# A change to a kernel

A Trainium2 kernel in Tile for eight cores. Each change is traced through the code before it is run; then its result is given, and at the end why.

## The inputs

From the reference program:

~~~python
D_MODEL = 1024
BATCH = 1
SEQ = 512
DEPTH = 1
HGRN_HEADS = 8
HGRN_DK = 128
HGRN_DV = 128
HGRN_WIDTH = HGRN_HEADS * HGRN_DK
HGRN_CHUNK = 64
CONV_CH = D_MODEL // 2
CONV_WIDTH = 31
N_EXPERTS = 16
N_GROUPS = 4
EXPERTS_PER_GROUP = N_EXPERTS // N_GROUPS
TOP_K = 2
EXPERT_FF = 512
IN_COLS = 4 * HGRN_WIDTH + 2 * CONV_CH + 2 * D_MODEL
EPS = 1e-6
kernel_name = "hgrn2_conformer_gated_moe_adaln"
_drawn_inputs = setup_float32
def setup_float32(seed: int = 0) -> dict:
    key = jax.random.key(0)
    ks = jax.random.split(key, 24)
    f32 = jnp.float32
    def nrm(k, shape, scale):
        return jax.random.normal(k, shape, f32) * scale
    H_DV = HGRN_HEADS * HGRN_DV
    return {
        "x": nrm(ks[0], (BATCH, SEQ, D_MODEL), 1.0),
        "c": nrm(ks[1], (BATCH, D_MODEL), 1.0),
        "w_ada": nrm(ks[2], (DEPTH, D_MODEL, 6 * D_MODEL), 0.5 * D_MODEL ** -0.5),
        "b_ada": nrm(ks[3], (DEPTH, 6 * D_MODEL), 0.02),
        "norm_mix_g": 1.0 + nrm(ks[4], (DEPTH, D_MODEL), 0.02),
        "w_in": nrm(ks[5], (DEPTH, D_MODEL, IN_COLS), D_MODEL ** -0.5),
        "hgrn_lb_logits": nrm(ks[6], (DEPTH, HGRN_WIDTH), 0.5),
        "hgrn_onorm_g": 1.0 + nrm(ks[7], (DEPTH, HGRN_HEADS, HGRN_DV), 0.02),
        "w_o_hgrn": nrm(ks[8], (DEPTH, H_DV, D_MODEL), H_DV ** -0.5),
        "conv_w": nrm(ks[9], (DEPTH, CONV_WIDTH, CONV_CH), CONV_WIDTH ** -0.5),
        "conv_b": nrm(ks[10], (DEPTH, CONV_CH), 0.02),
        "conv_ln_g": 1.0 + nrm(ks[11], (DEPTH, CONV_CH), 0.02),
        "conv_ln_b": nrm(ks[12], (DEPTH, CONV_CH), 0.02),
        "w_o_conv": nrm(ks[13], (DEPTH, CONV_CH, D_MODEL), CONV_CH ** -0.5),
        "w_out": nrm(ks[14], (DEPTH, D_MODEL, D_MODEL), D_MODEL ** -0.5),
        "norm_ffn_g": 1.0 + nrm(ks[15], (DEPTH, D_MODEL), 0.02),
        "w_router": nrm(ks[16], (D_MODEL, N_EXPERTS), D_MODEL ** -0.5),
        "router_bias": nrm(ks[17], (N_EXPERTS,), 0.01),
        "w_gate_e": nrm(ks[18], (DEPTH, N_EXPERTS, D_MODEL, EXPERT_FF), D_MODEL ** -0.5),
        "w_up_e": nrm(ks[19], (DEPTH, N_EXPERTS, D_MODEL, EXPERT_FF), D_MODEL ** -0.5),
        "w_down_e": nrm(ks[20], (DEPTH, N_EXPERTS, EXPERT_FF, D_MODEL), EXPERT_FF ** -0.5),
        "final_norm_g": 1.0 + nrm(ks[21], (D_MODEL,), 0.02),
    }
def setup_float32(seed=0):
    import zlib
    import numpy as np
    out = dict(_drawn_inputs(seed))
    spreads = {}
    factors = {'norm_mix_g': 4.899,
     'hgrn_onorm_g': 22.958,
     'conv_b': 34.136,
     'conv_ln_g': 51.424,
     'conv_ln_b': 64.0,
     'final_norm_g': 7.608,
     'norm_ffn_g': 8.0,
     'router_bias': 8.0}
    for name, (base, spread) in spreads.items():
        noise = np.random.default_rng([zlib.crc32(name.encode()), seed]).standard_normal(out[name].shape)
        drawn = base * np.exp(spread * noise) if base else spread * noise
        out[name] = __import__('jax').numpy.asarray(drawn.astype(out[name].dtype))
    for name, factor in factors.items():
        out[name] = (out[name] * factor).astype(out[name].dtype)
    return out
def setup_inputs():
    return {k: jnp.asarray(v).astype(jnp.bfloat16) for k, v in setup_float32(0).items()}
~~~

## The kernel

This version passes the check below. Parts that the changes do not touch are left out, as marked.

~~~python
import numpy as np
from concourse import mybir
import concourse.bass as bass
BF = mybir.dt.bfloat16
F16 = mybir.dt.float16
F32 = mybir.dt.float32
FR = mybir.dt.float32r
AF = mybir.ActivationFunctionType
OP = mybir.AluOpType
AX = mybir.AxisListType
GROUPS = [list(range(8))]
EPS = 1e-6
def input_shard_spec():
    a8 = ("core_a", "core_b", "hbm")
    return {
        "w_gate_e": (None, a8, None, None),
        "w_up_e": (None, a8, None, None),
        "w_down_e": (None, a8, None, None),
    }
def _consts():
    u = np.arange(128)[:, None]
    t = np.arange(128)[None, :]
    mats = [(u == t)]
# ... lines 24 to 33 left out
    id2 = (u % 64) == np.arange(64)[None, :]
    mats = np.concatenate(mats, 1)
    masks = np.concatenate(masks, 1)
    return mats.astype(np.float16), masks.astype(np.float16), id2.astype(np.float16)
def kernel(tc, ins, outs):
    ET = mybir.EngineType
    sb_cm = tc.sbuf_pool(name="sb", bufs=1)
    wk2_cm = tc.sbuf_pool(name="wk2", bufs=2)
    ps_cm = tc.psum_pool(name="ps", bufs=1)
    with sb_cm as sb, wk2_cm as wk2, ps_cm as ps:
        with tc.manual_schedule(engines={ET.PE, ET.Activation, ET.DVE, ET.SP, ET.Pool}):
            _body(tc, ins, outs, sb, wk2, ps)
def _body(tc, ins, outs, sb, wk2, ps):
    nc = tc.nc
    V, A, G, PE, SP = nc.vector, nc.scalar, nc.gpsimd, nc.tensor, nc.sync
    out = outs[0]
    mats_np, masks_np, id2_np = _consts()
    mats_d = nc.inline_tensor(mats_np, name="c_mats")
    masks_d = nc.inline_tensor(masks_np, name="c_masks")
    id2_d = nc.inline_tensor(id2_np, name="c_id2")
    NB = {"F": 3, "D": 2, "S": 2, "O": 1}
    def bank(tag, dtype=F32, shape=(128, 512)):
        return ps.tile(list(shape), dtype, name="bank" + tag, tag="bank" + tag, bufs=NB[tag])
    bulk = []
    def ld(o, i, paced=True, depth=2):
        ins_ = SP.dma_start(out=o, in_=i)
        if paced:
            if len(bulk) >= depth:
                tc.add_manual_dep(ins_.ins, bulk[-depth].ins.name,
                                  mybir.DependencyInfo(mybir.DependencyClass.Sync, mybir.DependencyReason.DATA),
                                  reason="pace")
            bulk.append(ins_)
        return ins_
    win, w_ada, x = ins["w_in"], ins["w_ada"], ins["x"]
    xt = sb.tile([128, 4, 1024], BF, name="xt")
    for j in range(2):
        A.dma_start(out=xt[:, j], in_=x[0, j * 128 : (j + 1) * 128, :])
    crow = sb.tile([16, 128], BF, name="crow")
    SP.dma_start(out=crow[0:8, :], in_=ins["c"][0].rearrange("(k f) -> k f", f=128))
    SP.dma_start(out=crow[8:16, :], in_=ins["norm_mix_g"][0].rearrange("(k f) -> k f", f=128))
    pid = SP.partition_id()
    bada1 = sb.tile([1, 256], BF, name="bada1")
    SP.dma_start(out=bada1[:], in_=ins["b_ada"][0:1, bass.ds(pid * 256, 256)])
    wada1 = sb.tile([128, 8, 256], BF, name="wada1")
    SP.dma_start(out=wada1[:], in_=w_ada[0, :, bass.ds(pid * 256, 256)].rearrange("(k p) c -> p k c", p=128))
    W = sb.tile([128, 8, 7, 128], BF, name="W")
    def ldw(slot, col, n=128, off=0, **kw):
        ld(W[:, :, slot, off : off + n],
           win[0, :, bass.ds(pid * n + col, n)].rearrange("(k p) c -> p k c", p=128), **kw)
    for j in range(2, 4):
        SP.dma_start(out=xt[:, j], in_=x[0, j * 128 : (j + 1) * 128, :])
    rows = sb.tile([32, 128], BF, name="rows")
    rowon = sb.tile([1, 128], BF, name="rowon")
    rows2 = sb.tile([33, 128], BF, name="rows2")
    G.memset(rows2[:], 0.0)
    rows3 = sb.tile([16, 64], BF, name="rows3")
    mats = sb.tile([128, 10, 128], F16, name="mats")
    masks = sb.tile([128, 576], F16, name="masks")
    id2 = sb.tile([128, 64], F16, name="id2")
    ldw(0, 1024)
    ldw(1, 2048)
    ldw(2, 0)
    ld(mats[:], mats_d[:, :].rearrange("p (m t) -> p m t", t=128))
    ldw(6, 4096, 64)
    ldw(6, 4608, 64, 64)
    for dup in range(2):
        SP.dma_start(out=rows2[0:31, dup * 64 : dup * 64 + 64], in_=ins["conv_w"][0, :, bass.ds(pid * 64, 64)])
    SP.dma_start(out=rows2[32:33, 0:64], in_=ins["conv_b"][0:1, bass.ds(pid * 64, 64)])
    SP.dma_start(out=rows2[32:33, 64:128], in_=ins["conv_b"][0:1, bass.ds(pid * 64, 64)])
    SP.dma_start(out=id2[:], in_=id2_d[:, :])
    ld(masks[:], masks_d[:, :])
    ldw(3, 3072)
    SP.dma_start(out=rowon[:], in_=ins["hgrn_onorm_g"][0, bass.ds(pid, 1), :])
    SP.dma_start(out=rows3[0:8, :], in_=ins["conv_ln_g"][0].rearrange("(k f) -> k f", f=64))
    SP.dma_start(out=rows3[8:16, :], in_=ins["conv_ln_b"][0].rearrange("(k f) -> k f", f=64))
    ldw(4, 5120)
    ldw(5, 6144)
    bada2 = sb.tile([1, 512], BF, name="bada2")
    SP.dma_start(out=bada2[:], in_=ins["b_ada"][0:1, bass.ds(pid * 512 + 2048, 512)])
    SP.dma_start(out=rows[0:8, :], in_=ins["norm_ffn_g"][0].rearrange("(k f) -> k f", f=128))
    SP.dma_start(out=rows[8:16, :], in_=ins["final_norm_g"].rearrange("(k f) -> k f", f=128))
    wada2 = sb.tile([128, 8, 512], BF, name="wada2")
    for h in range(2):
        ld(wada2[:, h * 4 : h * 4 + 4], w_ada[0, h * 512 : h * 512 + 512, bass.ds(pid * 512 + 2048, 512)].rearrange("(k p) c -> p k c", p=128))
    A.preload_act_table_set("natural_log_exp_and_others")
    onesb = sb.tile([128, 128], BF, name="onesb")
    V.memset(onesb[:], 1.0)
    eps_t = sb.tile([128, 2], F32, name="eps_t")
    V.memset(eps_t[:, 0:1], EPS)
    V.memset(eps_t[:, 1:2], 512 * EPS)
    ones = sb.tile([128, 128], F16, name="ones")
    V.memset(ones[:], 1.0)
    identb_t = sb.tile([128, 128], BF, name="identb")
    G.affine_select(identb_t[:], onesb[:], pattern=[[-1, 128]], compare_op=OP.is_equal, fill=0.0, base=0, channel_multiplier=1)
    identb = identb_t[:]
    ident_t = sb.tile([128, 128], F16, name="ident")
    G.affine_select(ident_t[:], ones[:], pattern=[[-1, 128]], compare_op=OP.is_equal, fill=0.0, base=0, channel_multiplier=1)
    ident = ident_t[:]
    U = sb.tile([128, 544], F16, name="U")
    G.memset(U[:], 0.0)
    onem = sb.tile([64, 64], FR, name="onem")
    G.memset(onem[:].bitcast(F32), -1.0 / 512)
    pr = bank("F", BF, (128, 16))
    PE.transpose(pr[:], crow[:], identb[0:16, 0:16])
    ce = sb.tile([128, 8], F32, name="ce")
    A.activation(ce[:], pr[:, 0:8], AF.Exp, scale=-1.0)
    V.tensor_scalar_add(ce[:], ce[:], 1.0)
    V.reciprocal(ce[:], ce[:])
    cact = sb.tile([128, 8], F16, name="cact")
    V.tensor_tensor(cact[:], pr[:, 0:8], ce[:], OP.mult)
    gmix = sb.tile([128, 8], F32, name="gmix")
    V.tensor_copy(gmix[:], pr[:, 8:16])
    def matvec(wt, btile, n):
        p = bank("F", F32, (128, n))
        for j in range(n):
            for k in range(8):
                PE.matmul(p[:, j : j + 1], lhsT=wt[:, k, j * 128 : (j + 1) * 128], rhs=cact[:, k : k + 1],
                          start=(k == 0), stop=False)
            PE.matmul(p[:, j : j + 1], lhsT=btile[0:1, j * 128 : (j + 1) * 128], rhs=ones[0:1, 0:1],
                      start=False, stop=True)
        return p
    m1s = sb.tile([128, 2], F32, name="m1s")
    m1 = sb.tile([128, 8, 2], F32, name="m1")
    m2 = sb.tile([128, 8, 4], F32, name="m2")
    uo = sb.tile([64, 8, 64], FR, name="uo")
    oo = sb.tile([128, 8, 64], F16, name="oo")
    gates = sb.tile([128, 2, 8, 64], F32, name="gates")
    c1_cm = tc.collective(replica_groups=GROUPS, shared_outs=[m1[:], uo[:], oo[:], gates[:], m2[:]], sems=6)
    c1 = c1_cm.__enter__()
    c1n = [0]
    def xchg(dst, src, **how):
        r = c1.sems[c1n[0]]
        c1n[0] += 1
        inc = c1.remote_dma_broadcast_einops(dst, src, remote_sem=r, **how)
        c1.wait_inc(r, inc, acquire=[dst])
    ss = sb.tile([128, 4], F32, name="ss")
    lr = sb.tile([128, 4], F32, name="lr")
    rx = sb.tile([128, 4], F32, name="rx")
    rxh = sb.tile([128, 4], BF, name="rxh")
    rxl = sb.tile([128, 4], F32, name="rxl")
    dg = sb.tile([128, 4, 2, 128], BF, name="dg")
    hT = sb.tile([128, 8, 512], FR, name="hT")
    def stat(j):
        junk = wk2.tile([128, 1024], BF, name="junk", tag="junk")
        if j % 2 == 0:
            A.activation(junk[:], xt[:, j], AF.Square, accum_out=ss[:, j : j + 1])
        else:
            V.scalar_tensor_tensor(junk[:], xt[:, j], 1.0, xt[:, j], OP.mult, OP.mult, accum_out=ss[:, j : j + 1])
    def rstd(jp):
        c2 = slice(2 * jp, 2 * jp + 2)
        A.activation(lr[:, c2], ss[:, c2], AF.Ln, scale=1.0 / 1024, bias=eps_t[:, 0:1])
        A.activation(rx[:, c2], lr[:, c2], AF.Exp, scale=-0.5)
        V.tensor_copy(rxh[:, c2], rx[:, c2])
        V.tensor_tensor(rxl[:, c2], rx[:, c2], rxh[:, c2], OP.subtract)
        for j in (2 * jp, 2 * jp + 1):
            V.tensor_scalar_mul(dg[:, j, 0, :], identb, rx[:, j : j + 1])
            V.tensor_scalar_mul(dg[:, j, 1, :], identb, rxl[:, j : j + 1])
    def xT(jp, tags):
        banks = [bank(t, F32, (128, 2, 2, 128)) for t in tags]
        for k in range(8):
            for jj in range(2):
                j = 2 * jp + jj
                for s_ in range(2):
                    PE.matmul(banks[k // 2][:, k % 2, jj, :], lhsT=xt[:, j, k * 128 : (k + 1) * 128], rhs=dg[:, j, s_, :],
                              start=(k % 2 == 0 and jj == 0 and s_ == 0), stop=(s_ == 1), skip_group_check=True)
        return banks
    stat(0)
    stat(1)
    rstd(0)
    p = matvec(wada1, bada1, 2)
    A.copy(m1s[:], p[:])
    xchg(m1[:], m1s[:], repeat="R p f -> S p R f")
    W32 = sb.tile([128, 8, 7, 128], FR, name="W32")
    for s_ in (0, 1, 2, 6):
        G.tensor_copy(W32[:, :, s_, :], W[:, :, s_, :])
    b0 = xT(0, "DDSS")
    stat(2)
    stat(3)
    rstd(1)
    b1 = xT(1, "FFFO")
    m1f = m1[:].rearrange("p r j -> p (r j)")
    sh1 = m1f[:, 0:8]
    A1 = sb.tile([128, 8], F32, name="A1")
    V.scalar_tensor_tensor(A1[:], m1f[:, 8:16], 1.0, gmix[:], OP.add, OP.mult)
    for jp, bb in enumerate((b0, b1)):
        c = slice(jp * 256, jp * 256 + 256)
        for k in range(8):
            src = bb[k // 2][:, k % 2].rearrange("p a b -> p (a b)")
            if k % 2 == 0:
                V.tensor_scalar(hT[:, k, c], src, A1[:, k : k + 1], sh1[:, k : k + 1], OP.mult, OP.add)
            else:
                A.activation(hT[:, k, c], src, AF.Identity, scale=A1[:, k : k + 1], bias=sh1[:, k : k + 1])
    pfi = [bank("D") for _ in range(2)]
    def tok_proj(js):
        for k in range(8):
            for j in js:
                PE.matmul(pfi[j // 2][:, (j % 2) * 256 : (j % 2) * 256 + 256], lhsT=hT[:, k, j * 128 : (j + 1) * 128],
                          rhs=W32[:, k, 0:2, :], start=(k == 0 and j % 2 == 0), stop=(k == 7), skip_group_check=True)
    tok_proj((0, 1))
    tok_proj((2, 3))
    woc = []
    for half, tg_ in enumerate(("xt", "W")):
        w_ = sb.tile([64, 4, 1024], BF, name=f"woc{half}", tag=tg_)
        woc.append(w_)
    who = sb.tile([128, 8, 1024], BF, name="who")
    wout = sb.tile([128, 8, 1024], BF, name="wout")
    xo = sb.tile([64, 1024], BF, name="xo")
    ld(xo[:], x[0, bass.ds(pid * 64, 64), :])
    ld(woc[0][:], ins["w_o_conv"][0, 0:256, :].rearrange("(r p) c -> p r c", p=64))
    for h in range(4):
        ld(who[:, 2 * h : 2 * h + 2], ins["w_o_hgrn"][0, h * 256 : h * 256 + 256, :].rearrange("(r p) c -> p r c", p=128))
    ld(woc[1][:], ins["w_o_conv"][0, 256:512, :].rearrange("(r p) c -> p r c", p=64))
    wrb = sb.tile([128, 8, 16], BF, name="wrb")
    ld(wrb[:], ins["w_router"].rearrange("(k p) e -> p k e", p=128), paced=False)
    rb = sb.tile([64, 16], BF, name="rb")
    ld(rb[:], ins["router_bias"][:].partition_broadcast(64), paced=False)
    for h in range(4):
        ld(wout[:, 2 * h : 2 * h + 2], ins["w_out"][0, h * 256 : h * 256 + 256, :].rearrange("(r p) c -> p r c", p=128))
    esel_np = np.zeros((8, 16, 2, 128), np.float16)
    for r in range(8):
# ... lines 254 to 256 left out
    tri_np = np.tile(np.tril(np.ones((4, 4)), -1).reshape(1, 16), (64, 1)).astype(np.float32)
    tri_d = nc.inline_tensor(tri_np, name="c_tri")
    esel = sb.tile([16, 2, 128], F16, name="esel")
    tri = sb.tile([64, 16], F32, name="tri")
    ld(esel[:], esel_d[bass.ds(pid, 1), :, :].rearrange("o e (j p) -> (o e) j p", j=2), paced=False)
    ld(tri[:], tri_d[:, :], paced=False)
    sp = sb.tile([128, 4, 128], F16, name="sp")
    vv = sb.tile([128, 4, 128], F16, name="vv")
    def fi(jj, w):
        return pfi[jj][:].rearrange("p (j w c) -> p j w c", j=2, w=2)[:, :, w, :]
    def logf_part(jj):
        cl = wk2.tile([128, 2, 128], F32, name="t1", tag="t1")
        V.tensor_scalar(cl[:], fi(jj, 0), -85.0, None, OP.max)
        A.activation(cl[:], cl[:], AF.Exp, scale=-1.0)
        A.activation(sp[:, jj * 2 : jj * 2 + 2, :], cl[:], AF.Ln, bias=1.0)
    def vv_part(jj):
        t2 = wk2.tile([128, 2, 128], F32, name="t2", tag="t2")
        A.activation(t2[:], fi(jj, 1), AF.Tanh, scale=0.5)
        V.scalar_tensor_tensor(vv[:, jj * 2 : jj * 2 + 2, :], t2[:], 1.0, fi(jj, 1), OP.add, OP.mult)
    def proj_mm(p, slot, ks):
        for k in ks:
            PE.matmul(p[:], lhsT=W32[:, k, slot, :], rhs=hT[:, k, :], start=(k == 0), stop=(k == 7))
    logf_part(0)
    logf_part(1)
    A.preload_act_table_set("exp_and_others")
    qT = sb.tile([128, 512], FR, name="qT")
    kT = sb.tile([128, 512], FR, name="kT")
    po = bank("O")
    def decay(terms):
        p = bank("D")
        for j in range(4):
            for n, (src, m) in enumerate(terms[j]):
                PE.matmul(p[:, j * 128 : (j + 1) * 128], lhsT=sp[:, src, :],
                          rhs=(ident if m == 0 else mats[:, m, :]),
                          start=(n == 0), stop=(n == len(terms[j]) - 1))
        return p
# ... lines 293 to 299 left out
    def omm(s, tcols, P_):
        PE.matmul(tcols, lhsT=vv[:, s, :], rhs=P_, start=(nmm[0] == 0), stop=(nmm[0] == total - 1),
                  skip_group_check=True)
        nmm[0] += 1
    dps, Xs, Ps, Es, sps = {}, {}, {}, {}, {}
    def D(l):
        dps[l] = decay(terms[l])
    def E(l):
        Es[l] = wk2.tile([128, 512], F32, name="E", tag="E", bufs=3)
        A.activation(Es[l][:], dps[l][:], AF.Exp, scale=-1.0)
    def halves(t, h):
        v = t[:].rearrange("p (b two h) -> p b two h", two=2, h=h)
        return v[:, :, 0, :], v[:, :, 1, :]
    def X(l, first=None):
        Xt = wk2.tile([128, 512], F16, name="X", tag="X", bufs=3)
        Xs[l] = Xt
        h = 1 << l
        x0_, x1_ = halves(Xt, h)
        e0_, e1_ = halves(Es[l], h)
        (first or G).tensor_tensor(x0_, halves(kT, h)[0], e0_, OP.mult)
        V.tensor_tensor(x1_, halves(qT, h)[1], e1_, OP.mult)
    def second(ap, l, j):
        h = 1 << l
        return ap[:, j * 128 : (j + 1) * 128].rearrange("p (b two h) -> p b two h", two=2, h=h)[:, :, 1, :]
    def S(l):
        p = bank("S")
        sps[l] = p
        for j in range(4):
            c = slice(j * 128, (j + 1) * 128)
            if l == "d":
                PE.matmul(p[:, c], lhsT=kT[:, c], rhs=qT[:, c], start=True, stop=True)
            elif l <= 6:
                PE.matmul(p[:, j * 64 : j * 64 + 64], lhsT=(kT if l == 0 else Xs[l])[:, c], rhs=second(Xs[l], l, j),
                          start=True, stop=True)
        if l == 7:
            for b in range(2):
                PE.matmul(p[:, b * 128 : (b + 1) * 128], lhsT=Xs[l][:, b * 256 : b * 256 + 128],
                          rhs=Xs[l][:, b * 256 + 128 : b * 256 + 256], start=True, stop=True)
        if l == 8:
            for s_ in range(2):
                PE.matmul(p[:, s_ * 256 : (s_ + 1) * 256], lhsT=Xs[l][:, s_ * 128 : (s_ + 1) * 128],
                          rhs=Xs[l][:, 256:512], start=True, stop=True)
    def P(l):
        p = sps[l]
        if l == "d":
            t = wk2.tile([128, 4, 128], F16, name="Pd", tag="Pd", bufs=1)
            V.tensor_tensor(t[:], p[:].rearrange("p (j t) -> p j t", j=4),
                            masks[:, 0:128].unsqueeze(1).to_broadcast([128, 4, 128]), OP.mult)
        elif l <= 6:
            t = wk2.tile([128, 4, 64], F16, name="P", tag="P")
            V.tensor_tensor(t[:], p[:, 0:256].rearrange("p (j t) -> p j t", j=4),
                            masks[:, 128 + l * 64 : 192 + l * 64].unsqueeze(1).to_broadcast([128, 4, 64]), OP.mult)
        elif l == 7:
            t = wk2.tile([128, 2, 128], F16, name="P7", tag="P")
            A.copy(t[:], p[:, 0:256].rearrange("p (j t) -> p j t", j=2))
        else:
            t = wk2.tile([128, 2, 256], F16, name="P8", tag="Pd", bufs=1)
            A.copy(t[:], p[:].rearrange("p (j t) -> p j t", j=2))
        Ps[l] = t
    def O(l):
        t = Ps[l]
        if l == "d":
            for j in range(4):
                omm(j, po[:, j * 128 : (j + 1) * 128], t[:, j, :])
        elif l <= 6:
            for j in range(4):
                omm(j, second(po, l, j), t[:, j, :])
        elif l == 7:
            for b in range(2):
                omm(2 * b, po[:, b * 256 + 128 : b * 256 + 256], t[:, b, :])
        else:
            for s_ in range(2):
                omm(s_, po[:, 256:512], t[:, s_, :])
    vv_part(0)
    vv_part(1)
    D(0)
    E(0)
    pq = bank("F")
    proj_mm(pq, 2, range(8))
    V.tensor_scalar(kT[:], Es[0][:], -1.0, 1.0, OP.mult, OP.add)
    D(1)
    E(1)
    A.copy(qT[:], pq[:])
    X0 = sb.tile([128, 512], FR, name="X0")
    Xs[0] = X0
    V.tensor_tensor(halves(X0, 1)[1], halves(qT, 1)[1], halves(Es[0], 1)[1], OP.mult)
    G.tensor_copy(W32[:, :, 3, :], W[:, :, 3, :])
    pcab = bank("F")
    proj_mm(pcab, 6, range(8))
    pr2 = bank("F", BF, (128, 34))
    PE.transpose(pr2[:, 0:33], rows2[:], identb[0:33, 0:33])
    wT = sb.tile([128, 34], F32, name="wT")
    V.tensor_copy(wT[:], pr2[:])
    D(2)
    S("d")
    S(0)
    X(1)
    P("d")
    tb = sb.tile([64, 512], F32, name="tb")
    A.activation(tb[:], pcab[64:128, :], AF.Tanh, scale=0.5)
    E(2)
    cdiag = sb.tile([128, 16, 64], F16, name="cdiag")
    for dup in range(2):
        q_ = slice(dup * 64, dup * 64 + 64)
        G.tensor_tensor(cdiag[q_], id2[q_].unsqueeze(1).to_broadcast([64, 16, 64]),
                        wT[q_, dup : dup + 32 : 2].unsqueeze(2).to_broadcast([64, 16, 64]), OP.mult)
    D(3)
    P(0)
    X(2, V)
    V.scalar_tensor_tensor(U[0:64, 30:542], tb[:], 1.0, pcab[0:64, :], OP.add, OP.mult)
    E(3)
    A.copy(U[64:128, 29:541], U[0:64, 30:542])
    O("d")
    S(1)
    pog = bank("F")
    proj_mm(pog, 3, range(4))
    X(3)
    P(1)
    O(0)
    D(4)
    E(4)
    G.tensor_copy(W32[:, :, 4, :], W[:, :, 4, :])
    S(2)
    proj_mm(pog, 3, range(4, 8))
    X(4, V)
    P(2)
    O(1)
    D(5)
    E(5)
    S(3)
    pc = bank("F", F32, (64, 512))
    def conv_mm(rng):
        for i in rng:
            PE.matmul(pc[:], lhsT=cdiag[:, i, :], rhs=U[:, 2 * i : 2 * i + 512], start=(i == 0), stop=(i == 15))
    conv_mm(range(0, 4))
    X(5)
    P(3)
    O(2)
    D(6)
    E(6)
    S(4)
    conv_mm(range(4, 8))
    X(6)
    P(4)
    O(3)
    D(7)
    E(7)
    S(5)
    conv_mm(range(8, 12))
    X(7, V)
    P(5)
    O(4)
    D(8)
    E(8)
    S(6)
    conv_mm(range(12, 16))
    X(8)
    P(6)
    O(5)
    G.tensor_copy(W32[:, :, 5, :], W[:, :, 5, :])
    us = sb.tile([64, 512], FR, name="us")
    A.activation(us[:], pc[:], AF.Identity, bias=wT[0:64, 32:33], scale=0.5)
    xchg(uo[:], us[:].rearrange("p (s t) -> p s t", s=8), rearrange="R p S t -> S p R t")
    S(7)
    P(7)
    S(8)
    P(8)
    O(6)
    sog = sb.tile([128, 512], F32, name="sog")
    A.activation(sog[:], pog[:], AF.Tanh, scale=0.5)
    A.preload_act_table_set("natural_log_exp_and_others")
    pr = bank("F", BF, (128, 34))
    PE.transpose(pr[:, 0:16], rows[0:16, :], identb[0:16, 0:16])
    PE.transpose(pr[:, 32:33], rowon[:], identb[0:1, 0:1])
    PE.transpose(pr[0:64, 16:32], rows3[:], identb[0:16, 0:16])
    cols = sb.tile([128, 34], F32, name="cols")
    V.tensor_copy(cols[:, 0:16], pr[:, 0:16])
    V.tensor_scalar_mul(cols[:, 32:33], pr[:, 32:33], 0.5)
    V.tensor_copy(cols[0:64, 16:32], pr[0:64, 16:32])
    gffn, gfin, gon, lng, lnb = cols[:, 0:8], cols[:, 8:16], cols[:, 32:33], cols[0:64, 16:24], cols[0:64, 24:32]
    O(7)
    O(8)
    assert nmm[0] == total
    V.scalar_tensor_tensor(sog[:], sog[:], 1.0, pog[:], OP.add, OP.mult)
    sq = sb.tile([128, 512], BF, name="sq")
    A.activation(sq[:], po[:], AF.Square)
    V.tensor_tensor(sog[:], sog[:], po[:], OP.mult)
    pss = bank("S")
    PE.matmul(pss[:], lhsT=onesb[:], rhs=sq[:], start=True, stop=True)
    pga = bank("F")
    proj_mm(pga, 4, range(8))
    rn = sb.tile([128, 512], F32, name="rn", tag="X0")
    A.activation(rn[:], pss[:], AF.Ln, scale=1.0 / 128, bias=eps_t[:, 1:2])
    A.activation(rn[:], rn[:], AF.Exp, scale=-0.5)
    og = sb.tile([128, 512], F16, name="og")
    V.scalar_tensor_tensor(og[:], sog[:], gon, rn[:], OP.mult, OP.mult)
    xchg(oo[:], og[:].rearrange("p (s t) -> p s t", s=8), rearrange="R p S t -> S p R t")
    pm = bank("D", F32, (64, 64))
    for r in range(8):
        PE.matmul(pm[:], lhsT=onem[:], rhs=uo[:, r, :], start=(r == 0), stop=(r == 7))
    uc = sb.tile([64, 8, 64], F32, name="uc")
    V.tensor_tensor(uc[:], uo[:], pm[:].unsqueeze(1).to_broadcast([64, 8, 64]), OP.add)
    usq = sb.tile([64, 8, 64], BF, name="usq")
    A.activation(usq[:], uc[:], AF.Square)
    pgb = bank("F")
    proj_mm(pgb, 5, range(8))
    pm2 = bank("D", F32, (64, 64))
    for r in range(8):
        PE.matmul(pm2[:], lhsT=onesb[0:64, 0:64], rhs=usq[:, r, :], start=(r == 0), stop=(r == 7))
    ru = sb.tile([64, 64], F32, name="ru")
    A.activation(ru[:], pm2[:], AF.Ln, scale=1.0 / 512, bias=eps_t[0:64, 0:1])
    A.activation(ru[:], ru[:], AF.Exp, scale=-0.5)
    A.preload_act_table_set("exp_and_others")
    gsend = sb.tile([128, 2, 512], F32, name="gsend")
    def gate(g, p):
        A.activation(gsend[:, g], p[:], AF.Tanh, scale=0.5)
        V.tensor_scalar(gsend[:, g], gsend[:, g], 0.5 / (1 + g), 0.5 / (1 + g), OP.mult, OP.add)
        xchg(gates[:, g], gsend[:, g].rearrange("p (s t) -> p s t", s=8), rearrange="R p S t -> S p R t")
    gate(0, pga)
    V.tensor_tensor(uc[:], uc[:], ru[:].unsqueeze(1).to_broadcast([64, 8, 64]), OP.mult)
    V.tensor_tensor(uc[:], uc[:], lng.unsqueeze(2).to_broadcast([64, 8, 64]), OP.mult)
    V.tensor_tensor(uc[:], uc[:], lnb.unsqueeze(2).to_broadcast([64, 8, 64]), OP.add)
    gate(1, pgb)
    ut = sb.tile([64, 8, 64], F32, name="ut")
    A.activation(ut[:], uc[:], AF.Tanh, scale=0.5)
    A.preload_act_table_set("natural_log_exp_and_others")
    uf = sb.tile([64, 8, 64], F16, name="uf")
    V.scalar_tensor_tensor(uf[:], ut[:], 1.0, uc[:], OP.add, OP.mult)
    p = matvec(wada2, bada2, 4)
    m2s = sb.tile([128, 4], F32, name="m2s")
    A.copy(m2s[:], p[:])
    xchg(m2[:], m2s[:], repeat="R p f -> S p R f")
    c1_cm.__exit__(None, None, None)
    m2f = m2[:].rearrange("p r j -> p (r j)")
    g1, sh2, g2 = m2f[:, 0:8], m2f[:, 8:16], m2f[:, 24:32]
    def bc(v, n=8):
        return v.unsqueeze(2).to_broadcast([128, n, 64])
    def bt(v, n=8):
        return v.unsqueeze(1).to_broadcast([128, n, 64])
    H = [slice(0, 4), slice(4, 8)]
    pxo = bank("S", BF, (128, 8, 64))
    for d in range(8):
        PE.transpose(pxo[:, d, :], xo[:, d * 128 : (d + 1) * 128], identb[0:64, 0:64])
    xoT = sb.tile([128, 8, 64], BF, name="xoT")
    A.copy(xoT[:], pxo[:])
    pya = bank("F", F32, (128, 8, 64))
    pyb = bank("F", F32, (128, 8, 64))
    ma = sb.tile([128, 8, 64], F32, name="ma")
    mb = sb.tile([128, 8, 64], F32, name="mb")
    mg = sb.tile([128, 8, 64], F16, name="mg")
    for d in range(8):
        for r in range(8):
            PE.matmul(pya[:, d, :], lhsT=who[:, r, d * 128 : (d + 1) * 128], rhs=oo[:, r, :],
                      start=(r == 0), stop=(r == 7))
    for d in range(8):
        for r in range(8):
            PE.matmul(pyb[:, d, :], lhsT=woc[r // 4][:, r % 4, d * 128 : (d + 1) * 128], rhs=uf[:, r, :],
                      start=(r == 0), stop=(r == 7))
    V.tensor_tensor(ma[:], gates[:, 0], pya[:], OP.mult)
    for h in H:
        V.tensor_tensor(mb[:, h], gates[:, 1, h], pyb[:, h], OP.mult)
        V.tensor_tensor(mg[:, h], ma[:, h], mb[:, h], OP.add)
    A2 = sb.tile([128, 8], F32, name="A2")
    V.scalar_tensor_tensor(A2[:], m2f[:, 16:24], 1.0, gffn, OP.add, OP.mult)
    wr = sb.tile([128, 8, 16], FR, name="wr")
    G.tensor_copy(wr[:], wrb[:])
    pmo = bank("F", F32, (128, 8, 64))
    for kh in range(2):
        for d in range(8):
            for r in range(kh * 4, kh * 4 + 4):
                PE.matmul(pmo[:, d, :], lhsT=wout[:, r, d * 128 : (d + 1) * 128], rhs=mg[:, r, :],
                          start=(kh == 0 and d == 0 and r == 0), stop=(r == 7), skip_group_check=True)
    x2 = sb.tile([128, 8, 64], F32, name="x2")
    sqx = sb.tile([128, 8, 64], BF, name="sqx", tag="sq")
    for h in H:
        V.tensor_tensor(x2[:, h], pmo[:, h], bc(g1[:, h], 4), OP.mult)
        V.tensor_tensor(x2[:, h], x2[:, h], xoT[:, h], OP.add)
        A.activation(sqx[:, h], x2[:, h], AF.Square)
    def rms_finish(s_, pq_):
        for k in range(8):
            PE.matmul(pq_[:], lhsT=onesb[:], rhs=s_[:, k, :], start=(k == 0), stop=(k == 7))
        rr_ = wk2.tile([128, 64], F32, name="rr", tag="rr")
        A.activation(rr_[:], pq_[:], AF.Ln, scale=1.0 / 1024, bias=eps_t[:, 0:1])
        A.activation(rr_[:], rr_[:], AF.Exp, scale=-0.5)
        return rr_
    xa = sb.tile([128, 8, 64], F32, name="xa", tag="ma")
    V.tensor_tensor(xa[:], x2[:], bc(A2[:]), OP.mult)
    rr = rms_finish(sqx, bank("D", F32, (128, 64)))
    def allgather(dst, src, pattern):
        with tc.collective(replica_groups=GROUPS, shared_outs=[dst], sems=1) as cc:
            (r,) = cc.sems
            inc = cc.remote_dma_broadcast_einops(dst, src, remote_sem=r, repeat=pattern)
            cc.wait_inc(r, inc, acquire=[dst])
    def alltoall(dst, src, pattern):
        with tc.collective(replica_groups=GROUPS, shared_outs=[dst], sems=1) as cc:
            (r,) = cc.sems
            inc = cc.remote_dma_broadcast_einops(dst, src, remote_sem=r, rearrange=pattern)
            cc.wait_inc(r, inc, acquire=[dst])
    wg = sb.tile([128, 2, 8, 512], BF, name="wg", tag="W32")
    wu = sb.tile([128, 2, 8, 512], BF, name="wu", tag="hT")
    wd = sb.tile([128, 2, 4, 1024], BF, name="wd", tag="who")
# ... lines 601 to 608 left out
    h2r = sb.tile([128, 8, 64], FR, name="h2r")
    h2 = sb.tile([128, 8, 64], F16, name="h2")
    h2T = [sb.tile([128, 4, 8, 64], F16, name=f"h2T{i}", tag=("gsend" if i == 0 else "wada1")) for i in range(2)]
# ... lines 612 to 619 left out
    sc = sb.tile([64, 16], F32, name="sc")
# ... lines 621 to 623 left out
    sel = sb.tile([64, 16], F32, name="sel")
    V.tensor_tensor(sel[:], sc[:], rb[:], OP.add)
    def rank(v, ng):
        aj = v.unsqueeze(2).to_broadcast([64, ng, 4, 4])
        ai = v.unsqueeze(3).to_broadcast([64, ng, 4, 4])
        gt = sb.tile([64, ng, 4, 4], F32, name=f"gt{ng}")
        eq = sb.tile([64, ng, 4, 4], F32, name=f"eq{ng}")
# ... lines 631 to 635 left out
        cnt = sb.tile([64, ng, 4], F32, name=f"cnt{ng}")
# ... lines 637 to 640 left out
    m = sb.tile([64, 4, 4], F32, name="m")
    V.tensor_scalar(m[:], cnt[:], 1.5, None, OP.is_lt)
    sm = sb.tile([64, 4, 4], F32, name="sm")
    V.tensor_tensor(sm[:], sel3, m[:], OP.mult)
    gs = sb.tile([64, 1, 4], F32, name="gs")
    V.tensor_reduce(gs[:, 0, :], sm[:], axis=AX.X, op=OP.add)
    cnt2 = rank(gs[:], 1)
    gm = sb.tile([64, 4], F32, name="gm")
# ... lines 649 to 651 left out
    wsum = sb.tile([64, 1], F32, name="wsum")
    V.tensor_reduce(wsum[:], m[:].rearrange("p g i -> p (g i)"), axis=AX.X, op=OP.add)
    V.reciprocal(wsum[:], wsum[:])
    comb = sb.tile([64, 16], F16, name="comb")
# ... lines 656 to 658 left out
    cts = sb.tile([16, 64], F16, name="cts")
    V.tensor_copy(cts[:], pct[:])
    combT = sb.tile([16, 8, 64], F16, name="combT")
    allgather(combT[:], cts[:], "R e t -> S e R t")
    A.preload_act_table_set("silu_and_others")
    a_all = sb.tile([128, 8, 512], BF, name="a_all", tag="wada2")
    x2h = sb.tile([128, 8, 64], F16, name="x2h")
# ... lines 666 to 668 left out
    def nxt():
        ci[0] += 1
        return bank(cyc[(ci[0] - 1) % 7])
    def hrhs(k):
        return h2T[k // 4][:, k % 4].rearrange("p r t -> p (r t)")
    cbt = []
    for e in range(2):
        for f in range(4):
# ... lines 677 to 681 left out
            if f == 0:
                pcb_ = nxt()
                PE.matmul(pcb_[:], lhsT=esel[:, e, :], rhs=combT[:].rearrange("e r t -> e (r t)"), start=True, stop=True)
                cb_ = wk2.tile([128, 512], F16, name="cb_", tag="cb_")
                A.copy(cb_[:], pcb_[:])
                cbt.append(cb_)
            sg = wk2.tile([128, 512], BF, name="sg", tag="sg")
            A.activation(sg[:], pg[:], AF.Silu)
            sg2 = wk2.tile([128, 512], BF, name="sg2", tag="sg2")
# ... lines 691 to 693 left out
    yTt = sb.tile([128, 2, 4, 512], BF, name="yTt", tag="W")
    yRt = sb.tile([128, 2, 8, 4, 64], BF, name="yRt", tag="xt")
# ... lines 696 to 709 left out
    sq3 = sb.tile([128, 8, 64], BF, name="sq3")
    x3 = sb.tile([128, 8, 64], F32, name="x3", tag="uc")
# ... lines 712 to 722 left out
    ofin = sb.tile([128, 8, 64], BF, name="ofin")
    pot = bank("F", BF, (64, 8, 128))
    oall = [sb.tile([64, 8, 512], BF, name=f"oall{i}", tag=("wout" if i == 0 else "W32")) for i in range(2)]
    orow = [sb.tile([64, 512], BF, name=f"orow{i}") for i in range(2)]
# ... lines 727 to 734 left out
~~~

## The check

Each version is built for the chip and then run in the instruction-level simulator with its race detector on. The run must end, and the outputs must be finite and agree with the reference within bounds. A version can fail by a data race, a semaphore race, a deadlock, NaN or inf, wrong values, a read of memory that it has not written, or a refusal by the build. The simulator fills memory that was never written with NaN and refuses most reads of bytes that still belong to an earlier tile. Tile gives a tile its slot at its first write; tiles of one tag take their slots in the order in which the code first writes them, while other ready work may be reordered; a deadlock over slots is found when the kernel is built.

## Change 1, to the kernel above

~~~diff
--- before.py
+++ after.py
@@ -92,15 +92,15 @@
     id2 = sb.tile([128, 64], F16, name="id2")
     ldw(0, 1024)
     ldw(1, 2048)
-    ldw(2, 0)
-    ld(mats[:], mats_d[:, :].rearrange("p (m t) -> p m t", t=128))
-    ldw(6, 4096, 64)
-    ldw(6, 4608, 64, 64)
     for dup in range(2):
         SP.dma_start(out=rows2[0:31, dup * 64 : dup * 64 + 64], in_=ins["conv_w"][0, :, bass.ds(pid * 64, 64)])
     SP.dma_start(out=rows2[32:33, 0:64], in_=ins["conv_b"][0:1, bass.ds(pid * 64, 64)])
     SP.dma_start(out=rows2[32:33, 64:128], in_=ins["conv_b"][0:1, bass.ds(pid * 64, 64)])
     SP.dma_start(out=id2[:], in_=id2_d[:, :])
+    ldw(2, 0)
+    ld(mats[:], mats_d[:, :].rearrange("p (m t) -> p m t", t=128))
+    ldw(6, 4096, 64)
+    ldw(6, 4608, 64, 64)
     ld(masks[:], masks_d[:, :])
     ldw(3, 3072)
     SP.dma_start(out=rowon[:], in_=ins["hgrn_onorm_g"][0, bass.ds(pid, 1), :])
@@ -129,7 +129,7 @@
     ident_t = sb.tile([128, 128], F16, name="ident")
     G.affine_select(ident_t[:], ones[:], pattern=[[-1, 128]], compare_op=OP.is_equal, fill=0.0, base=0, channel_multiplier=1)
     ident = ident_t[:]
-    U = sb.tile([128, 544], F16, name="U")
+    U = sb.tile([128, 272], F16, name="U")
     G.memset(U[:], 0.0)
     onem = sb.tile([64, 64], FR, name="onem")
     G.memset(onem[:].bitcast(F32), -1.0 / 512)
@@ -155,10 +155,10 @@
     m1s = sb.tile([128, 2], F32, name="m1s")
     m1 = sb.tile([128, 8, 2], F32, name="m1")
     m2 = sb.tile([128, 8, 4], F32, name="m2")
-    uo = sb.tile([64, 8, 64], FR, name="uo")
+    uo = sb.tile([64, 8, 2, 32], FR, name="uo")
     oo = sb.tile([128, 8, 64], F16, name="oo")
     gates = sb.tile([128, 2, 8, 64], F32, name="gates")
-    c1_cm = tc.collective(replica_groups=GROUPS, shared_outs=[m1[:], uo[:], oo[:], gates[:], m2[:]], sems=6)
+    c1_cm = tc.collective(replica_groups=GROUPS, shared_outs=[m1[:], uo[:], oo[:], gates[:], m2[:]], sems=7)
     c1 = c1_cm.__enter__()
     c1n = [0]
     def xchg(dst, src, **how):
@@ -204,7 +204,7 @@
     A.copy(m1s[:], p[:])
     xchg(m1[:], m1s[:], repeat="R p f -> S p R f")
     W32 = sb.tile([128, 8, 7, 128], FR, name="W32")
-    for s_ in (0, 1, 2, 6):
+    for s_ in (0, 1, 2):
         G.tensor_copy(W32[:, :, s_, :], W[:, :, s_, :])
     b0 = xT(0, "DDSS")
     stat(2)
@@ -223,7 +223,7 @@
                 V.tensor_scalar(hT[:, k, c], src, A1[:, k : k + 1], sh1[:, k : k + 1], OP.mult, OP.add)
             else:
                 A.activation(hT[:, k, c], src, AF.Identity, scale=A1[:, k : k + 1], bias=sh1[:, k : k + 1])
-    pfi = [bank("D") for _ in range(2)]
+    pfi = [bank("S") for _ in range(2)]
     def tok_proj(js):
         for k in range(8):
             for j in js:
@@ -238,10 +238,10 @@
     who = sb.tile([128, 8, 1024], BF, name="who")
     wout = sb.tile([128, 8, 1024], BF, name="wout")
     xo = sb.tile([64, 1024], BF, name="xo")
-    ld(xo[:], x[0, bass.ds(pid * 64, 64), :])
     ld(woc[0][:], ins["w_o_conv"][0, 0:256, :].rearrange("(r p) c -> p r c", p=64))
     for h in range(4):
         ld(who[:, 2 * h : 2 * h + 2], ins["w_o_hgrn"][0, h * 256 : h * 256 + 256, :].rearrange("(r p) c -> p r c", p=128))
+    ld(xo[:], x[0, bass.ds(pid * 64, 64), :])
     ld(woc[1][:], ins["w_o_conv"][0, 256:512, :].rearrange("(r p) c -> p r c", p=64))
     wrb = sb.tile([128, 8, 16], BF, name="wrb")
     ld(wrb[:], ins["w_router"].rearrange("(k p) e -> p k e", p=128), paced=False)
@@ -276,9 +276,6 @@
     def proj_mm(p, slot, ks):
         for k in ks:
             PE.matmul(p[:], lhsT=W32[:, k, slot, :], rhs=hT[:, k, :], start=(k == 0), stop=(k == 7))
-    logf_part(0)
-    logf_part(1)
-    A.preload_act_table_set("exp_and_others")
     qT = sb.tile([128, 512], FR, name="qT")
     kT = sb.tile([128, 512], FR, name="kT")
     po = bank("O")
@@ -351,10 +348,10 @@
                             masks[:, 128 + l * 64 : 192 + l * 64].unsqueeze(1).to_broadcast([128, 4, 64]), OP.mult)
         elif l == 7:
             t = wk2.tile([128, 2, 128], F16, name="P7", tag="P")
-            A.copy(t[:], p[:, 0:256].rearrange("p (j t) -> p j t", j=2))
+            V.tensor_copy(t[:], p[:, 0:256].rearrange("p (j t) -> p j t", j=2))
         else:
             t = wk2.tile([128, 2, 256], F16, name="P8", tag="Pd", bufs=1)
-            A.copy(t[:], p[:].rearrange("p (j t) -> p j t", j=2))
+            V.tensor_copy(t[:], p[:].rearrange("p (j t) -> p j t", j=2))
         Ps[l] = t
     def O(l):
         t = Ps[l]
@@ -370,45 +367,60 @@
         else:
             for s_ in range(2):
                 omm(s_, po[:, 256:512], t[:, s_, :])
+    pq = bank("F")
+    proj_mm(pq, 2, range(8))
+    pr2 = bank("F", BF, (128, 34))
+    PE.transpose(pr2[:, 0:33], rows2[:], identb[0:33, 0:33])
+    logf_part(0)
+    logf_part(1)
+    wT = sb.tile([128, 34], F32, name="wT")
+    V.tensor_copy(wT[:], pr2[:])
+    cdiag = sb.tile([128, 16, 2, 64], F16, name="cdiag")
+    G.memset(cdiag[0:64, 0:1, 1, :], 0.0)
+    cd = [(0, 0, 0, 16, 0), (1, 1, 0, 16, 0), (1, 0, 0, 16, 1), (0, 1, 1, 16, 1)]
+    def cdiag_part(i, eng):
+        q, p_, d0, d1, w0 = cd[i]
+        q_ = slice(q * 64, q * 64 + 64)
+        n = d1 - d0
+        eng.tensor_tensor(cdiag[q_, d0:d1, p_, :], id2[q_].unsqueeze(1).to_broadcast([64, n, 64]),
+                          wT[q_, w0 : w0 + 2 * n : 2].unsqueeze(2).to_broadcast([64, n, 64]), OP.mult)
+    D(0)
+    E(0)
+    V.tensor_copy(qT[:], pq[:])
+    V.tensor_copy(W32[:, :, 6, :], W[:, :, 6, :])
+    pcab = bank("F")
+    proj_mm(pcab, 6, range(4))
+    D(1)
+    E(1)
+    V.tensor_scalar(kT[:], Es[0][:], -1.0, 1.0, OP.mult, OP.add)
+    A.preload_act_table_set("exp_and_others")
     vv_part(0)
     vv_part(1)
-    D(0)
-    E(0)
-    pq = bank("F")
-    proj_mm(pq, 2, range(8))
-    V.tensor_scalar(kT[:], Es[0][:], -1.0, 1.0, OP.mult, OP.add)
-    D(1)
-    E(1)
-    A.copy(qT[:], pq[:])
     X0 = sb.tile([128, 512], FR, name="X0")
     Xs[0] = X0
     V.tensor_tensor(halves(X0, 1)[1], halves(qT, 1)[1], halves(Es[0], 1)[1], OP.mult)
+    cdiag_part(0, G)
+    cdiag_part(1, G)
     G.tensor_copy(W32[:, :, 3, :], W[:, :, 3, :])
-    pcab = bank("F")
-    proj_mm(pcab, 6, range(8))
-    pr2 = bank("F", BF, (128, 34))
-    PE.transpose(pr2[:, 0:33], rows2[:], identb[0:33, 0:33])
-    wT = sb.tile([128, 34], F32, name="wT")
-    V.tensor_copy(wT[:], pr2[:])
+    proj_mm(pcab, 6, range(4, 8))
+    X(1, V)
     D(2)
     S("d")
     S(0)
-    X(1)
-    P("d")
     tb = sb.tile([64, 512], F32, name="tb")
     A.activation(tb[:], pcab[64:128, :], AF.Tanh, scale=0.5)
     E(2)
-    cdiag = sb.tile([128, 16, 64], F16, name="cdiag")
-    for dup in range(2):
-        q_ = slice(dup * 64, dup * 64 + 64)
-        G.tensor_tensor(cdiag[q_], id2[q_].unsqueeze(1).to_broadcast([64, 16, 64]),
-                        wT[q_, dup : dup + 32 : 2].unsqueeze(2).to_broadcast([64, 16, 64]), OP.mult)
+    P("d")
+    cdiag_part(2, V)
+    cdiag_part(3, V)
     D(3)
     P(0)
     X(2, V)
-    V.scalar_tensor_tensor(U[0:64, 30:542], tb[:], 1.0, pcab[0:64, :], OP.add, OP.mult)
+    tbv = tb[:].rearrange("p (s two) -> p s two", two=2)
+    cav = pcab[0:64, :].rearrange("p (s two) -> p s two", two=2)
+    V.scalar_tensor_tensor(U[0:64, 15:271], tbv[:, :, 0], 1.0, cav[:, :, 0], OP.add, OP.mult)
+    V.scalar_tensor_tensor(U[64:128, 15:271], tbv[:, :, 1], 1.0, cav[:, :, 1], OP.add, OP.mult)
     E(3)
-    A.copy(U[64:128, 29:541], U[0:64, 30:542])
     O("d")
     S(1)
     pog = bank("F")
@@ -426,83 +438,91 @@
     O(1)
     D(5)
     E(5)
+    sog = sb.tile([128, 512], F32, name="sog")
+    A.activation(sog[:], pog[:], AF.Tanh, scale=0.5)
     S(3)
-    pc = bank("F", F32, (64, 512))
+    pc = bank("F", F32, (128, 256))
     def conv_mm(rng):
         for i in rng:
-            PE.matmul(pc[:], lhsT=cdiag[:, i, :], rhs=U[:, 2 * i : 2 * i + 512], start=(i == 0), stop=(i == 15))
-    conv_mm(range(0, 4))
+            PE.matmul(pc[:], lhsT=cdiag[:, i].rearrange("p a b -> p (a b)"), rhs=U[:, i : i + 256],
+                      start=(i == 0), stop=(i == 15))
+    conv_mm(range(0, 8))
     X(5)
     P(3)
     O(2)
     D(6)
     E(6)
+    G.tensor_copy(W32[:, :, 5, :], W[:, :, 5, :])
     S(4)
-    conv_mm(range(4, 8))
-    X(6)
+    conv_mm(range(8, 16))
+    X(6, V)
     P(4)
     O(3)
     D(7)
     E(7)
+    us = sb.tile([128, 256], FR, name="us")
+    V.tensor_scalar(us[:], pc[:], 0.5, wT[:, 32:33], OP.mult, OP.add)
+    for p_ in range(2):
+        xchg(uo[:, :, p_, :], us[p_ * 64 : p_ * 64 + 64, :].rearrange("p (s t) -> p s t", s=8),
+             rearrange="R p S t -> S p R t")
     S(5)
-    conv_mm(range(8, 12))
     X(7, V)
     P(5)
     O(4)
     D(8)
     E(8)
+    A.preload_act_table_set("natural_log_exp_and_others")
     S(6)
-    conv_mm(range(12, 16))
-    X(8)
+    X(8, V)
     P(6)
     O(5)
-    G.tensor_copy(W32[:, :, 5, :], W[:, :, 5, :])
-    us = sb.tile([64, 512], FR, name="us")
-    A.activation(us[:], pc[:], AF.Identity, bias=wT[0:64, 32:33], scale=0.5)
-    xchg(uo[:], us[:].rearrange("p (s t) -> p s t", s=8), rearrange="R p S t -> S p R t")
+    pga = bank("F")
+    proj_mm(pga, 4, range(0, 4))
     S(7)
     P(7)
     S(8)
     P(8)
     O(6)
-    sog = sb.tile([128, 512], F32, name="sog")
-    A.activation(sog[:], pog[:], AF.Tanh, scale=0.5)
-    A.preload_act_table_set("natural_log_exp_and_others")
+    V.scalar_tensor_tensor(sog[:], sog[:], 1.0, pog[:], OP.add, OP.mult)
     pr = bank("F", BF, (128, 34))
     PE.transpose(pr[:, 0:16], rows[0:16, :], identb[0:16, 0:16])
     PE.transpose(pr[:, 32:33], rowon[:], identb[0:1, 0:1])
     PE.transpose(pr[0:64, 16:32], rows3[:], identb[0:16, 0:16])
     cols = sb.tile([128, 34], F32, name="cols")
+    O(7)
     V.tensor_copy(cols[:, 0:16], pr[:, 0:16])
     V.tensor_scalar_mul(cols[:, 32:33], pr[:, 32:33], 0.5)
     V.tensor_copy(cols[0:64, 16:32], pr[0:64, 16:32])
     gffn, gfin, gon, lng, lnb = cols[:, 0:8], cols[:, 8:16], cols[:, 32:33], cols[0:64, 16:24], cols[0:64, 24:32]
-    O(7)
+    sq = sb.tile([128, 512], BF, name="sq")
+    rn = sb.tile([128, 512], F32, name="rn", tag="X0")
+    og = sb.tile([128, 512], F16, name="og")
+    pss = bank("S")
+    TH = [slice(0, 256), slice(256, 512)]
+    def o_sq(h):
+        A.activation(sq[:, h], po[:, h], AF.Square)
+        V.tensor_tensor(sog[:, h], sog[:, h], po[:, h], OP.mult)
+    def o_fin(h):
+        PE.matmul(pss[:, h], lhsT=onesb[:], rhs=sq[:, h], start=True, stop=True)
+        A.activation(rn[:, h], pss[:, h], AF.Ln, scale=1.0 / 128, bias=eps_t[:, 1:2])
+        A.activation(rn[:, h], rn[:, h], AF.Exp, scale=-0.5)
+        V.scalar_tensor_tensor(og[:, h], sog[:, h], gon, rn[:, h], OP.mult, OP.mult)
+    o_sq(TH[0])
     O(8)
     assert nmm[0] == total
-    V.scalar_tensor_tensor(sog[:], sog[:], 1.0, pog[:], OP.add, OP.mult)
-    sq = sb.tile([128, 512], BF, name="sq")
-    A.activation(sq[:], po[:], AF.Square)
-    V.tensor_tensor(sog[:], sog[:], po[:], OP.mult)
-    pss = bank("S")
-    PE.matmul(pss[:], lhsT=onesb[:], rhs=sq[:], start=True, stop=True)
-    pga = bank("F")
-    proj_mm(pga, 4, range(8))
-    rn = sb.tile([128, 512], F32, name="rn", tag="X0")
-    A.activation(rn[:], pss[:], AF.Ln, scale=1.0 / 128, bias=eps_t[:, 1:2])
-    A.activation(rn[:], rn[:], AF.Exp, scale=-0.5)
-    og = sb.tile([128, 512], F16, name="og")
-    V.scalar_tensor_tensor(og[:], sog[:], gon, rn[:], OP.mult, OP.mult)
-    xchg(oo[:], og[:].rearrange("p (s t) -> p s t", s=8), rearrange="R p S t -> S p R t")
     pm = bank("D", F32, (64, 64))
     for r in range(8):
-        PE.matmul(pm[:], lhsT=onem[:], rhs=uo[:, r, :], start=(r == 0), stop=(r == 7))
+        PE.matmul(pm[:], lhsT=onem[:], rhs=uo[:, r].rearrange("p a b -> p (a b)"), start=(r == 0), stop=(r == 7))
+    uof = uo[:].rearrange("p r a b -> p r (a b)")
     uc = sb.tile([64, 8, 64], F32, name="uc")
-    V.tensor_tensor(uc[:], uo[:], pm[:].unsqueeze(1).to_broadcast([64, 8, 64]), OP.add)
+    o_sq(TH[1])
+    o_fin(TH[0])
+    o_fin(TH[1])
+    xchg(oo[:], og[:].rearrange("p (s t) -> p s t", s=8), rearrange="R p S t -> S p R t")
+    V.tensor_tensor(uc[:], uof, pm[:].unsqueeze(1).to_broadcast([64, 8, 64]), OP.add)
     usq = sb.tile([64, 8, 64], BF, name="usq")
     A.activation(usq[:], uc[:], AF.Square)
-    pgb = bank("F")
-    proj_mm(pgb, 5, range(8))
+    proj_mm(pga, 4, range(4, 8))
     pm2 = bank("D", F32, (64, 64))
     for r in range(8):
         PE.matmul(pm2[:], lhsT=onesb[0:64, 0:64], rhs=usq[:, r, :], start=(r == 0), stop=(r == 7))
@@ -510,21 +530,24 @@
     A.activation(ru[:], pm2[:], AF.Ln, scale=1.0 / 512, bias=eps_t[0:64, 0:1])
     A.activation(ru[:], ru[:], AF.Exp, scale=-0.5)
     A.preload_act_table_set("exp_and_others")
+    pgb = bank("F")
+    proj_mm(pgb, 5, range(8))
     gsend = sb.tile([128, 2, 512], F32, name="gsend")
     def gate(g, p):
         A.activation(gsend[:, g], p[:], AF.Tanh, scale=0.5)
         V.tensor_scalar(gsend[:, g], gsend[:, g], 0.5 / (1 + g), 0.5 / (1 + g), OP.mult, OP.add)
         xchg(gates[:, g], gsend[:, g].rearrange("p (s t) -> p s t", s=8), rearrange="R p S t -> S p R t")
-    gate(0, pga)
     V.tensor_tensor(uc[:], uc[:], ru[:].unsqueeze(1).to_broadcast([64, 8, 64]), OP.mult)
     V.tensor_tensor(uc[:], uc[:], lng.unsqueeze(2).to_broadcast([64, 8, 64]), OP.mult)
     V.tensor_tensor(uc[:], uc[:], lnb.unsqueeze(2).to_broadcast([64, 8, 64]), OP.add)
-    gate(1, pgb)
+    gate(0, pga)
     ut = sb.tile([64, 8, 64], F32, name="ut")
     A.activation(ut[:], uc[:], AF.Tanh, scale=0.5)
+    gate(1, pgb)
     A.preload_act_table_set("natural_log_exp_and_others")
     uf = sb.tile([64, 8, 64], F16, name="uf")
-    V.scalar_tensor_tensor(uf[:], ut[:], 1.0, uc[:], OP.add, OP.mult)
+    nat = lambda t: t[:].rearrange("p r (a b) -> p r b a", a=2)
+    V.scalar_tensor_tensor(uf[:].rearrange("p r (b a) -> p r b a", a=2), nat(ut), 1.0, nat(uc), OP.add, OP.mult)
     p = matvec(wada2, bada2, 4)
     m2s = sb.tile([128, 4], F32, name="m2s")
     A.copy(m2s[:], p[:])
@@ -549,15 +572,15 @@
     mg = sb.tile([128, 8, 64], F16, name="mg")
     for d in range(8):
         for r in range(8):
-            PE.matmul(pya[:, d, :], lhsT=who[:, r, d * 128 : (d + 1) * 128], rhs=oo[:, r, :],
+            PE.matmul(pyb[:, d, :], lhsT=woc[r // 4][:, r % 4, d * 128 : (d + 1) * 128], rhs=uf[:, r, :],
                       start=(r == 0), stop=(r == 7))
     for d in range(8):
         for r in range(8):
-            PE.matmul(pyb[:, d, :], lhsT=woc[r // 4][:, r % 4, d * 128 : (d + 1) * 128], rhs=uf[:, r, :],
+            PE.matmul(pya[:, d, :], lhsT=who[:, r, d * 128 : (d + 1) * 128], rhs=oo[:, r, :],
                       start=(r == 0), stop=(r == 7))
-    V.tensor_tensor(ma[:], gates[:, 0], pya[:], OP.mult)
+    V.tensor_tensor(mb[:], gates[:, 1], pyb[:], OP.mult)
     for h in H:
-        V.tensor_tensor(mb[:, h], gates[:, 1, h], pyb[:, h], OP.mult)
+        V.tensor_tensor(ma[:, h], gates[:, 0, h], pya[:, h], OP.mult)
         V.tensor_tensor(mg[:, h], ma[:, h], mb[:, h], OP.add)
     A2 = sb.tile([128, 8], F32, name="A2")
     V.scalar_tensor_tensor(A2[:], m2f[:, 16:24], 1.0, gffn, OP.add, OP.mult)
~~~

### Trace

1. The hunks in order.
 - Loads: `rows2`, `id2` move before `ldw(2, 0)`, `mats` and slot 6 on SP.
 - `U` becomes [128,272]; `uo` becomes [64,8,2,32]; collective `sems` goes 6→7.
 - The G copy of W32 slot 6 goes; V makes it later.
 - `pfi` moves from tag D to tag S.
 - The `xo` load goes after `who`.
 - `logf_part` and the exp preload move later. P(7) and P(8) copy on V.
 - The front is reordered: `pq`, `pr2`, logf, `wT`; `cdiag` becomes [128,16,2,64] in four parts; `pcab` splits 0-4/4-8.
 - `U` is written by two V operations. The conv is two-phase, with `pc` [128,256].
 - `us` becomes [128,256], sent by two exchanges. `sog` tanh moves earlier; `pga` splits; the o-norm runs in halves.
 - `pm` reads `uo[:, r]` flattened; `uf` undoes the phase order. `pyb` runs before `pya`.

2. Loads. Does the rows2 DMA still follow `G.memset(rows2[:], 0.0)`? The memset is traced above it, so Tile orders the write after it. Row 31 remains 0. `ld(woc[1][:]...)` has tag W with one slot, so SP waits there for the last W reader, `G.tensor_copy(W32[:, :, 5, :], ...)`. That copy follows X(3) and X(5) on G, which need loads queued earlier (`mats`, `rows2`, `id2`). No cycle; `xo` now sits ahead of that wait, and its reader is much later.

3. Conv algebra. Let Z[n] be the padded input with v[t] at t+30; the output is y[t] = sum of w[k]·Z[t+k]. Even v[2s] is Z[2(s+15)], hence `U[0:64, 15:271]`; odd v[2s+1] is Z[2(s+15)+1], hence `U[64:128, 15:271]`.
 - For y[2s]: U0[s+i]·w[2i] + U1[s+i]·w[2i+1]. Entries (0,0,0,16,0) and (1,0,0,16,1) take columns 0..30 and 1..31 of wT; column 31 is the zero row.
 - For y[2s+1]: U1[s+i]·w[2i] + U0[s+i]·w[2i-1]. Entry (1,1,0,16,0) gives the first; (0,1,1,16,1) has n=15, d=1..15, columns 1..29, the second. At d=0 the weight is zero, from `G.memset(cdiag[0:64, 0:1, 1, :], 0.0)`.
 - The rhs at i=0 is columns 0..255, at i=7 columns 7..262, at i=15 columns 15..270, inside 272 and zeroed by the memset at the edges. All of cdiag is written before `conv_mm`. The algebra closes.

4. wT. `V.tensor_copy(wT[:], pr2[:])` reads column 33, while the transpose writes 33 columns. Is that an unwritten read? The Trainium skill page on PSUM states that a 2-byte transpose writes in pairs and pairs a last odd slot with zero, so column 33 is written. Bias `wT[:, 32:33]` is `conv_b` on both halves, from the two one-row DMAs.

5. Partition starts. cdiag's inputs `id2[q_]` and `wT[q_]` start together at 0 or 64. The write to `U[64:128]` has SBUF input `tb` at 0 and PSUM input `pcab` at 0, so only one SBUF tensor. Output at 64 with inputs at 0 keeps a 64-partition block. The two U writes are disjoint, and the removed A copy leaves no reader behind.

6. Exchange. us column s is time 2s+a, so core S owns columns 32S..32S+31; `(s t)` with s=8 gives t=32. Source [64,8,32] and destination `uo[:, :, p_, :]` [64,8,32] agree. Semaphores used: m1, two for uo, oo, two for gates, m2 = 7, equal to `sems=7`, one each. Could a peer's p_=1 bytes collide with the p_=0 acquire? Per sender each block is 32 columns at offset 0 or 32 of its row, disjoint. `pm` reads both blocks after both acquires. The second source starts at partition 64 and its destination at 0; the Trainium skill does not say how this helper treats that, but a DMA addresses partitions independently on each side.

7. Phase order back. uo's flat index is 32a+b, and the norm works per column, so order is irrelevant until `uf`. `nat` reads r,b,a with steps 64,1,32 and writes position 2b+a, natural time. Is this legal? `scalar_tensor_tensor` gets three unmergeable free dims on its inputs, and other printed uses have at most two. The Trainium skill gives three 3-D patterns for the plain two-tensor layout, which has no immediate, and does not give this instruction's layout. The question stays open as a build risk.

8. Tag F: pq, pr2, pcab, pog, pc, pga, pr, pgb, matvec, pyb, pya, pmo, three slots. pog needs pr2 read (wT, earlier). pc needs pq (qT copy). pga needs pcab (tb and both U writes). pr needs pc (us). pgb needs pog: the `sog` scalar_tensor_tensor stands before it. The matvec needs pr, read by the `cols` copies. pyb first takes pga's slot, read by `gate(0, pga)`, since slots go at first write; pya then needs pgb, read by `gate(1, pgb)`. Every release is traced first.

9. Tags S and D. pfi takes S after the b0 banks are read into hT; S("d") and S(0) need both pfi read, and `vv_part(1)` stands before them. Thereafter S(1) follows P("d"), S(3) follows P(1), pss follows P(7). D(2) needs E(0), D(8) needs E(6), pm needs E(7). D(1) waits behind pcab's first half, whose weights V copies before needing E(0). No cycle.

10. SBUF rotation. E(3) reuses E(0), whose readers kT and X0 come earlier; E(8) follows X(5). X(4) follows S(1), X(8) follows S(5). P7 follows O(5), P8 follows O("d"). `rn` takes X0 after S(0). Among shown resized tiles cdiag grows 2048 bytes, U shrinks 544 and us 1024: small growth, and the total cannot be formed.

11. Halved o-norm. `o_sq(TH[0])` reads po[:,0:256] before O(8). O(7) writes columns 128:256 and 384:512; O(8) writes only 256:512, so the first half is final. The PSUM page allows a synchronised read inside an open group, and Tile orders PE against readers by bank. In pss the second `start=True` clears bits, not the first half's data, already a finished sum. po's accumulation continues without a new start.

12. Activation tables. E(0) and E(1) run Exp in the set that holds exp and ln; tanh in vv, tb and sog follows the exp preload; the ln preload follows E(8), before the next Ln. gate(1) tanh precedes the last switch. Each function is in an active set.

13. Moved products. V copies slot 6 before pcab; slot 5 is copied before pgb. `mb` is full before the loop adds it. The partial pga and pcab groups keep their own banks. `cols` is written before `gon` and `lng` are read.

14. Weighing. No certain fault was found. The riskiest new access is the strided `nat` operand, followed by the partition-shifted exchange of us; data flow for uo closes at the two `wait_inc` acquires before `pm`. The conv algebra, slot orders and semaphore count all close. A pass is expected, with a build refusal as the main alternative.

Verdict before the run: it passes the check (chance of passing: 72 in 100).

### Result

The version was refused by the build.

~~~text
AssertionError: scalar_tensor_tensor: in0 lowers to [[512, 64], [64, 8], [1, 32], [32, 2]], which has 3 free dimensions of more than one element; the compiler back end takes at most two besides the partition dimension (contiguous dimensions merge: slice or rearrange the operand so that they do, or issue one scalar_tensor_tensor per outer index) (the compiler back end: "ScalarTensorTensor instruction requires 2D or 3D inputs")
~~~

## Trying a fix

Step 7 named it: in0 is `nat(ut)`, whose free pairs [64, 8], [1, 32], [32, 2] cannot merge; `nat(uc)` has the same form. One instruction per phase leaves two pairs and keeps the phase order. The two new `U` writes index one phase already.

~~~diff
--- before.py
+++ after.py
@@ -548,5 +548,7 @@
     uf = sb.tile([64, 8, 64], F16, name="uf")
     nat = lambda t: t[:].rearrange("p r (a b) -> p r b a", a=2)
-    V.scalar_tensor_tensor(uf[:].rearrange("p r (b a) -> p r b a", a=2), nat(ut), 1.0, nat(uc), OP.add, OP.mult)
+    for p_ in range(2):
+        V.scalar_tensor_tensor(uf[:].rearrange("p r (b a) -> p r b a", a=2)[:, :, :, p_], nat(ut)[:, :, :, p_], 1.0,
+                               nat(uc)[:, :, :, p_], OP.add, OP.mult)
     p = matvec(wada2, bada2, 4)
     m2s = sb.tile([128, 4], F32, name="m2s")
~~~

Each input becomes [64, 8], [1, 32], and the output positions 2b+p_ of all rows have step 2, so no operand exceeds two free dimensions. The two writes are disjoint and together fill `uf` before the `pyb` matmuls. No tile, slot or semaphore is added. The left risk is a fault behind the refusal, such as the partition-shifted `uo` exchange or the read of `po` inside its open group; a pass is likelier. Chance of passing: 82 in 100.

The patched version passed the check.

The pass confirms that the build accepts one instruction per phase and that the outputs agree; the patched version was not run on a chip. The patch cures the fault and keeps the two-phase convolution, and `uf` is still written in natural time order from the phase-ordered `ut` and `uc`. It gives up only the single instruction: V now issues two. The exchange of `us` and the split o-norm passed only together with the rest, so no run proves either alone.

## Why change 1 failed

The rule is the builder's, stated by its message: after contiguous dimensions merge, a `scalar_tensor_tensor` operand may keep at most two besides the partition dimension. Two neighbours merge only when the outer step equals the inner step times the inner count. Before the change, this line took `ut[:]` and `uc[:]` whole, which merge into one free dimension each, so the limit was never near.

On a chip. The build refuses this version, so no program exists and nothing reaches a chip.

The trace in hindsight. Step 7 stopped short of a conclusion. It derived the right facts, "steps 64,1,32" and "three unmergeable free dims on its inputs", and noted that "other printed uses have at most two", then left the matter "open as a build risk". Step 14 ranked the operand riskiest, and its forecast of a pass was wrong. The layout that step 7 took from the Trainium skill's page on DVE scalar operands has three 3-D patterns and no immediate, while this instruction carries the immediate 1.0, so that layout could not settle the case.

The printed code gave a hint: every other printed `scalar_tensor_tensor`, such as the ones writing `vv` and `U`, keeps to two free dimensions or fewer.

Step 10 is right to set E(8) after X(5): PE issues S(5), which reads the tile that X(5) writes, before D(8), whose bank E(8) reads. Its figure for `us` also holds: 256 against 512 columns of four bytes, on twice the partitions, shrinks by 1024 bytes per partition.

To carry over. When a change gives `scalar_tensor_tensor` a sliced or rearranged operand, write out its steps and counts, merge what merges, and count the free dimensions left: more than two are refused by the build.
